# A change to a kernel

A Trainium2 kernel in raw Bass. Each change is traced through the code before it is run; then its result is given, and at the end why.

## The inputs

From the reference program:

~~~python
D_MODEL = 1024
BATCH = 1
SEQ = 256
DEPTH = 2
CHUNK = 64
HEAD_DIM = 64
D_POOL = D_MODEL // 4
POOL_WINDOWS = (2, 4, 8, 16)
N_POOL_GROUPS = len(POOL_WINDOWS)
POOL_GROUP = D_POOL // N_POOL_GROUPS
D_CHUNK = 3 * D_MODEL // 8
N_CHUNK_HEADS = D_CHUNK // HEAD_DIM
LEFT_CHUNKS = 8
BAND = (LEFT_CHUNKS + 1) * CHUNK
REL_CLIP = 128
D_SB = D_MODEL - D_POOL - D_CHUNK
N_SB_HEADS = D_SB // HEAD_DIM
SB_BLOCK = 128
D_IN = D_POOL + 3 * D_CHUNK + 3 * D_SB
D_FF = ((8 * D_MODEL // 3 + 127) // 128) * 128
N_EXPERTS = 8
TOP_K = 2
D_FF_EXPERT = D_FF
N_DENSE = (DEPTH + 1) // 2
N_MOE = DEPTH // 2
ALPHA = (2.0 * DEPTH) ** 0.25
BETA = (8.0 * DEPTH) ** -0.25
LN_EPS = 1e-5
RMS_EPS = 1e-6
NEG_INF = -1e30
GRID_W = 64
BLOCK = 128
NA_HEADS = 8
NA_ROW_K = 8
NA_COL_K = 16
SW_Q_HEADS = 8
SW_KV_HEADS = 2
SW_WINDOW = 128
DIFF_HEADS = 4
N_BRANCH = 3
BRANCH_W = 512
D_FF_2 = 2816
ROPE_THETA = 10000.0
EPS = 1e-6
NEG = -1e30
A_W = NA_HEADS * HEAD_DIM
B_QW = SW_Q_HEADS * HEAD_DIM
def setup_inputs(seed=0):
    out = dict(first_inputs(seed))
    for name, value in second_inputs(seed + 1).items():
        if name != "x":
            out[name + "_2"] = value
    return out
def setup_inputs(seed=0):
    import zlib
    import numpy as np
    out = dict(_drawn_inputs(seed))
    spreads = {}
    factors = {'pool_scale': 3.155, 'sw_sink_2': 8.0, 'diff_lambda_k1_2': 4.998, 'ffn2_post_g_2': 2.706}
    for name, (base, spread) in spreads.items():
        noise = np.random.default_rng([zlib.crc32(name.encode()), seed]).standard_normal(out[name].shape)
        drawn = base * np.exp(spread * noise) if base else spread * noise
        out[name] = __import__('jax').numpy.asarray(drawn.astype(out[name].dtype))
    for name, factor in factors.items():
        out[name] = (out[name] * factor).astype(out[name].dtype)
    return out
~~~

## The kernel

This version passes the check below. Parts that the changes do not touch are left out, as marked.

~~~python
import math
from contextlib import ExitStack
import numpy as np
import concourse.bass as bass
from concourse import mybir
F32 = mybir.dt.float32
F32R = mybir.dt.float32r
BF16 = mybir.dt.bfloat16
ALU = mybir.AluOpType
ACT = mybir.ActivationFunctionType
AX_X = mybir.AxisListType.X
P = 128
D = 1024
S = 256
TT = S // P
KD = D // P
HD = 64
N_LAYERS = 2
FF = 2816
FCH = 256
N_FCH = FF // FCH
N_EXPERTS = 8
CHUNK_HEADS = 6
SB_HEADS = 6
NA_HEADS = 8
# ... lines 26 to 30 left out
D_IN = 2560
REL_CLIP = 128
NA_ROWS = 4
GRID_W = 64
# ... lines 35 to 38 left out
SCALE = 1.0 / math.sqrt(HD)
POOL_WINDOWS = (2, 4, 8, 16)
QA, KA, VA, QB, KB, QC, KC, VC, GL = 0, 512, 1024, 1536, 2048, 2304, 2816, 3328, 3840
# ... lines 42 to 65 left out
class Chunk:
    def __init__(self, half, rest):
        self.half, self.rest = half, rest
    def at(self, base):
        return self.half * 2 + (self.rest + base)
    def turns(self, first):
        return self.half + (self.rest // 2 + first)
    def next(self, n=1):
        return Chunk(self.half, self.rest + n)
# ... lines 75 to 77 left out
def program(nc, a, out):
    with ExitStack() as ctx:
        def sb(name, shape, dt=F32):
            return ctx.enter_context(nc.sbuf_tensor(name, shape, dt))
        def sem(name):
            return ctx.enter_context(nc.semaphore(name))
        raw_a = sb("raw_a", [P, 2, 4096])
# ... lines 85 to 99 left out
        sc = sb("sc", [P, 2, TT, S])
        pT = sb("pT", [P, 2, TT, S])
        bias = sb("bias", [P, 2, TT, S])
        mask = sb("mask", [P, TT, S])
# ... lines 104 to 134 left out
        zcol = stat[:, 144:145]
        acc = ctx.enter_context(nc.psum_tensor("acc", [P, 4, 512], F32))
# ... lines 137 to 142 stand in the diff
        s_xin = sem("s_xin")
        s_al = [sem("s_al0"), sem("s_al1")]
        s_bl = sem("s_bl")
        s_ahi = sem("s_ahi")
        s_alo = sem("s_alo")
        s_aused = sem("s_aused")
# ... lines 149 to 151 left out
        s_pp = sem("s_pp")
        s_ppa = sem("s_ppa")
        s_ppv = sem("s_ppv")
        s_acc = sem("s_acc")
# ... lines 156 to 169 left out
        s_pool = sem("s_pool")
# ... lines 171 to 178 stand in the diff
        s_pv = sem("s_pv")
        s_o = sem("s_o")
        s_biasl = [sem("s_biasl0"), sem("s_biasl1")]
        s_bias = sem("s_bias")
# ... lines 183 to 188 stand in the diff
        s_plb = sem("s_plb")
# ... lines 190 to 212 left out
        GAINS = gain_rows()
        block = ctx.enter_context(nc.Block())
        def wide(w, cols, n=512):
            return w.rearrange("(k p) n -> p k n", p=P)[:, :, cols:cols + n]
        def ffn_walk(eng, experts, a_side, b_side, head, tail, final=False):
            head()
            if experts == 1:
                turns = (N_FCH - 1) // 2 - final
                with eng.Fori(0, turns) as i:
                    for r in range(2):
                        both(a_side, b_side, Chunk(i, r), 0, i * 2 + (r + 1), 0, i * 2 + r)
                if final:
                    for r in range(2):
                        both(a_side, b_side, Chunk(turns, r), 0, turns * 2 + r + 1, 0, turns * 2 + r)
                tail(Chunk((N_FCH - 1) // 2, 0), 0, N_FCH - 1)
                return
            def pair(ep, last):
                base = ep * N_FCH
                with eng.Fori(0, (N_FCH - 1) // 2) as i:
                    for r in range(2):
                        both(a_side, b_side, Chunk(i + base, r), ep * 2, i * 2 + (r + 1), ep * 2, i * 2 + r)
                both(a_side, b_side, Chunk(base + 5, 0), ep * 2 + 1, 0, ep * 2, N_FCH - 1)
                with eng.Fori(0, (N_FCH - 1) // 2) as i:
                    for r in range(2):
                        both(a_side, b_side, Chunk(i + base + 5, 1 + r), ep * 2 + 1, i * 2 + (r + 1),
                             ep * 2 + 1, i * 2 + r)
                if not last:
                    both(a_side, b_side, Chunk(base + 10, 1), ep * 2 + 2, 0, ep * 2 + 1, N_FCH - 1)
            with eng.Fori(0, experts // 2 - 1) as ep:
                pair(ep, False)
            pair(experts // 2 - 1, True)
            tail(Chunk((experts // 2) * N_FCH - 1, 1), experts - 1, N_FCH - 1)
# ... lines 245 to 248 left out
        def _(sp):
            n = Tally()
            sp.dma_start(x[:, :, :], a["x"][0].rearrange("(t p) d -> p t d", p=P)).then_inc(s_xin, 16)
            n["b"] = 1
            def weight(src, k, cols):
                slot = n["a"] % 2
                if n["a"] >= 2:
                    sp.wait_ge(s_alo, n["a"] - 1)
                dst = raw_a[:, slot, 0:k * cols].rearrange("p (k n) -> p k n", k=k)
                for j in range(2):
                    sp.dma_start(dst[:, j * k // 2:(j + 1) * k // 2, :], src[:, j * k // 2:(j + 1) * k // 2, :]) \
                      .then_inc(s_al[slot], 16)
                n["a"] += 1
            def ffn(wg, wu, wd, experts, f0g, f0u):
                a0, b0 = n["a"], n["b"]
                def side_a(c, e, j):
                    slot = (a0 + c.rest) % 2
                    sp.wait_ge(s_alo, c.at(a0 - 1))
                    for g, (w, f0) in enumerate(((wg, f0g), (wu, f0u))):
                        v = w[bass.ds(e * D, D), bass.ds(j * FCH + f0, FCH)]
                        sp.dma_start(raw_a[:, slot, g * 2048:(g + 1) * 2048].rearrange("p (k n) -> p k n", k=KD),
                                     v.rearrange("(k p) n -> p k n", p=P)).then_inc(s_al[slot], 16)
                def side_b(c, e, j):
                    sp.wait_ge(s_blo, c.at(b0))
                    v = wd[bass.ds(e * FF + j * FCH, FCH), :]
                    sp.dma_start(raw_b[:, :].rearrange("p (k n) -> p k n", k=2),
                                 v.rearrange("(k p) n -> p k n", p=P)).then_inc(s_bl, 16)
                ffn_walk(sp, experts, side_a, side_b, lambda: side_a(Chunk(0, 0), 0, 0), side_b)
                n["a"] += experts * N_FCH
                n["b"] += experts * N_FCH
            for i in range(N_LAYERS):
                for j in range(D_IN // 512):
                    weight(wide(a["w_in"][i], 512 * j), KD, 512)
                for j in range(2):
                    weight(wide(a["w_out"][i], 512 * j), KD, 512)
                if i == 0:
                    ffn(a["ffn_wg"][0], a["ffn_wu"][0], a["ffn_wd"][0], 1, 0, 0)
                else:
                    ffn(a["moe_wg"][0].rearrange("e d f -> (e d) f"), a["moe_wu"][0].rearrange("e d f -> (e d) f"),
                        a["moe_wd"][0].rearrange("e f d -> (e f) d"), N_EXPERTS, 0, 0)
            for l in range(N_LAYERS):
                ffn(a["ffn1_w_gu_2"][l], a["ffn1_w_gu_2"][l], a["ffn1_w_down_2"][l], 1, 0, FF)
                w = a["w_in_2"][l]
                for br, cols in enumerate((((QA, 512), (KA, 512), (VA, 512)), ((QB, 512), (KB, 256)),
                                           ((QC, 512), (KC, 512), (VC, 512)))):
                    for c0, width in cols:
                        weight(wide(w, c0, width), KD, width)
                    for j in range(2):
                        weight(wide(w, GL + 1024 * br + 512 * j), KD, 512)
                    weight(a["w_branch_2"][l, br].rearrange("(k p) n -> p k n", p=P), 4, 1024)
                for j in range(2):
                    weight(wide(a["w_out_2"][l], 512 * j), KD, 512)
                ffn(a["ffn2_w_gu_2"][l], a["ffn2_w_gu_2"][l], a["ffn2_w_down_2"][l], 1, 0, FF)
            sp.wait_ge(s_x, 2 * N_LAYERS + 3 * N_LAYERS)
            sp.dma_start(out[0].rearrange("(t p) d -> p t d", p=P), x[:, :, :]).then_inc(s_out, 16)
            sp.wait_ge(s_out, 16)
        @block.tensor
        def _(pe):
# ... lines 307 to 376 left out
                def gate_up(c, e, j):
                    slot = (a0 + c.rest) % 2
                    pe.wait_ge(s_alo, c.at(a0 + 1))
                    if c.rest == 0:
                        wait_pp()
                    else:
                        pe.wait_ge(s_ppv, c.half * 4 + (2 * c.rest + ppv0))
                    wh = hi_a[:, slot, :].rearrange("p (g k n) -> p g k n", g=2, k=KD)
                    wl = lo_a[:, slot, :].rearrange("p (g k n) -> p g k n", g=2, k=KD)
                    for tt in range(TT):
                        for k in range(KD):
                            ts = slice(tt * P, (tt + 1) * P)
                            mm = split3(pp[:, tt, :], uT_hi[:, k, ts], uT_lo[:, k, ts], wh[:, :, k, :],
                                        wl[:, :, k, :], k == 0, k == KD - 1)
                        mm.then_inc(s_pp, 1)
# ... lines 392 to 414 left out
                def side_b(c, e, j):
                    down(c, False)
                    turn(c.next())
# ... lines 418 to 430 left out
            def attention(kind, q0, k0, v0, maps):
# ... lines 432 to 452 left out
                def pt(it):
                    I = i0 + it
                    if I >= 2:
                        pe.wait_ge(s_pte, I - 1)
                    if kind == "diff":
# ... lines 458 to 464 stand in the diff
                            mm = nc.tensor.transpose(acc[:, 2 + I % 2, kt * S + tt * P:kt * S + (tt + 1) * P],
                                                     w[:, tt, kt * P:(kt + 1) * P], ident[:, :])
                    mm.then_inc(s_pt, 1)
                def pv(it):
                    I = i0 + it
# ... lines 470 to 503 left out
                pv(items - 1)
                n["map"] += maps
# ... lines 506 to 511 stand in the diff
                if n["acc"]:
                    pe.wait_ge(s_accfree, n["acc"])
# ... lines 514 to 560 left out
            for l in range(N_LAYERS):
# ... lines 562 to 582 left out
                ffn(1, l + 1 == N_LAYERS)
        @block.scalar
# ... lines 585 to 598 stand in the diff
                for g in range(groups):
                    n["g"] += 1
                    act.wait_ge(s_tps, n["g"])
# ... lines 602 to 633 stand in the diff
                        act.wait_ge(s_pp, c.half * 4 + (2 * c.rest + tt + 1 + pp0))
                        nc.scalar.activation(rows[:, tt, 0:FCH], pp[:, tt, 0:FCH], ACT.Silu).then_inc(s_ppa, 1)
                def down_side(c):
                    act.wait_ge(s_tps, c.at(g0 + 1))
                    nc.scalar.activation(hT_hi[:, 0:2, :].rearrange("p k s -> p (k s)"), tp[:, (g0 + c.rest) % 2, :],
                                         ACT.Copy).then_inc(s_thi, 1)
                    act.wait_ge(s_bl, c.half * 32 + 16 * (c.rest + b0))
# ... lines 641 to 657 stand in the diff
                n["g"] += k
                n["pp"] += 2 * k
            def squares(srcs, final=None):
                for k, (src, col, b) in enumerate(srcs):
# ... lines 662 to 669 left out
                    nc.scalar.activation(scratch, src, ACT.Square, bias=b, accum_out=ss[:, col:col + 1]) \
                      .then_inc(s_ss, 1)
# ... lines 672 to 678 stand in the diff
                                                accum_out=psums[:, M % 4, tt:tt + 1])
                if kind == "sw":
                    h = m // 2 + 4 * (m % 2)
# ... lines 682 to 701 stand in the diff
                n["m0"], n["i0"] = n["map"], n["item"]
                def pair():
# ... lines 704 to 706 left out
                      .then_inc(s_qkT, 1)
# ... lines 708 to 715 stand in the diff
                    I = n["i0"] + it
# ... lines 717 to 737 left out
                act.wait_ge(s_nmean, n["nmean"])
# ... lines 739 to 744 stand in the diff
            for i in range(N_LAYERS):
# ... lines 746 to 751 left out
# ... lines 752 to 762 stand in the diff
                    n["pp"] += 2
                ffn(N_EXPERTS if i == 1 else 1)
# ... lines 765 to 768 left out
            for l in range(N_LAYERS):
# ... lines 770 to 782 left out
                nc.scalar.activation(lam_e[:, :], lam_s[:, :], ACT.Exp).then_inc(s_lame, 1)
                pre()
                for br, (kind, cols) in enumerate((("na", ((0, 512), (512, 512), (1024, 512))),
                                                   ("sw", ((0, 512), (512, 256))),
                                                   ("diff", ((0, 512), (512, 512), (1024, 512))))):
                    for c0, width in cols:
# ... lines 789 to 808 stand in the diff
        def _(dve):
            n = Tally()
            def link(ins):
                n["dve"] += 1
                ins.then_inc(s_dve, 1)
                dve.wait_ge(s_dve, n["dve"])
            def signal(s):
                dve.sem_inc(s, 1)
            def lo_chunk_a():
                slot = n["a"] % 2
                n["a"] += 1
                dve.wait_ge(s_ahi, n["a"])
                nc.vector.tensor_tensor(lo_a[:, slot, :], raw_a[:, slot, :], hi_a[:, slot, :].bitcast(F32),
                                        ALU.subtract).then_inc(s_alo, 1)
            def lo_groups(hi, lo, groups):
                for g in range(groups):
# ... lines 825 to 827 left out
                    nc.vector.tensor_tensor(lo[:, 2 * g:2 * g + 2, :].rearrange("p k s -> p (k s)"),
                                            tp[:, (n["g"] - 1) % 2, :],
# ... lines 830 to 839 stand in the diff
# ... lines 840 to 844 left out
# ... lines 845 to 851 stand in the diff
                    nc.vector.tensor_tensor(lo_a[:, slot, :], raw_a[:, slot, :], hi_a[:, slot, :].bitcast(F32),
                                            ALU.subtract).then_inc(s_alo, 1)
                def hidden(c, e):
                    for tt in range(TT):
                        dve.wait_ge(s_ppa, c.half * 4 + (2 * c.rest + tt + 1 + ppa0))
                        o, s, u = rows[:, tt, FCH:2 * FCH], rows[:, tt, 0:FCH], pp[:, tt, FCH:2 * FCH]
                        if experts == 1:
                            ins = nc.vector.tensor_tensor(o, s, u, ALU.mult)
                        else:
                            ins = nc.vector.scalar_tensor_tensor(out=o, in0=s, scalar=gates[:, tt, bass.ds(e, 1)],
                                                                 in1=u, op0=ALU.mult, op1=ALU.mult)
                        ins.then_inc(s_ppv, 1)
                def down_side(c):
                    dve.wait_ge(s_thi, c.at(hi0 + 1))
                    nc.vector.tensor_tensor(hT_lo[:, 0:2, :].rearrange("p k s -> p (k s)"), tp[:, (g0 + c.rest) % 2, :],
                                            hT_hi[:, 0:2, :].rearrange("p k s -> p (k s)").bitcast(F32),
                                            ALU.subtract).then_inc(s_tlo, 1)
                    dve.wait_ge(s_bhi, c.at(b0 + 1))
# ... lines 870 to 881 stand in the diff
# ... lines 882 to 886 left out
            def layer_norm():
                n["acc"] += 1
                dve.wait_ge(s_acc, n["acc"])
# ... lines 890 to 906 left out
            def rows_ready():
                signal(s_rows)
            def attention(kind, maps, dst, width):
# ... lines 910 to 913 left out
                def scores(m):
# ... lines 915 to 924 left out
                    else:
                        add = mask[:, :, :]
                    if kind == "diff":
                        ins = nc.vector.tensor_scalar(s_o_, s_in, SCALE, None, ALU.mult)
                    else:
                        ins = nc.vector.scalar_tensor_tensor(out=s_o_, in0=s_in, scalar=SCALE, in1=add, op0=ALU.mult,
                                                             op1=ALU.add)
                    link(ins)
                    signal(s_sc)
# ... lines 934 to 948 stand in the diff
                        link(nc.vector.tensor_reduce(negmax[:, M % 4, :], s_o_, AX_X, ALU.max, negate=True))
                        nc.vector.tensor_scalar(negmax[:, M % 4, :], negmax[:, M % 4, :], nsink[:, h:h + 1], None,
                                                ALU.min).then_inc(s_nm, 1)
# ... lines 952 to 960 stand in the diff
                        link(nc.vector.reciprocal(rsum[:, (M + k) % 4, :], psums[:, (M + k) % 4, :]))
                    link(nc.vector.tensor_scalar(rsum[:, (M + 1) % 4, :], rsum[:, (M + 1) % 4, :], nlam, None,
# ... lines 963 to 971 left out
                def output(it):
                    I, M = i0 + it, m0 + it
# ... lines 974 to 983 left out
                    else:
# ... lines 985 to 988 left out
                        ins = nc.vector.tensor_tensor(o, src, rsum[:, M % 4, :].unsqueeze(2).to_broadcast([P, TT, vw]),
                                                      ALU.mult)
                    ins.then_inc(s_o, 1)
                if not biased and kind != "diff":
                    n["maskl"] += 1
                    dve.wait_ge(s_mask, 16 * mask_index[kind][n["layer"]])
                for m in range(per):
# ... lines 996 to 1001 stand in the diff
                            scores(per * (it + 1) + m)
                        if kind == "diff":
# ... lines 1004 to 1010 stand in the diff
# ... lines 1011 to 1013 left out
            def rotate(width, regroup):
                heads = width // HD
# ... lines 1016 to 1043 left out
            signal(s_rows)
# ... lines 1045 to 1050 stand in the diff
                n["layer"] = i
# ... lines 1052 to 1071 left out
                for tt in range(TT):
                    for k, (c0, c1) in enumerate(((0, 256), (256, 640), (640, 1024))):
                        link(nc.vector.scalar_tensor_tensor(out=t[:, tt, c0:c1], in0=t[:, tt, c0:c1],
                                                            scalar=rstd[:, tt * 3 + k:tt * 3 + k + 1],
                                                            in1=vec[:, slot, c0:c1], op0=ALU.mult, op1=ALU.mult))
                signal(s_vecused)
# ... lines 1078 to 1087 stand in the diff
                    for tt in range(TT):
# ... lines 1089 to 1117 left out
            for l in range(N_LAYERS):
# ... lines 1119 to 1158 left out
                for br, (kind, cols) in enumerate((("na", ((0, 512), (512, 512), (1024, 512))),
# ... lines 1160 to 1185 left out
                        signal(s_vecused)
# ... lines 1187 to 1193 stand in the diff
                            ins = nc.vector.tensor_tensor(rows[:, tt, 1536 + 512 * j:2048 + 512 * j], pp[:, tt, :],
# ... lines 1195 to 1197 left out
                        signal(s_merge)
# ... lines 1199 to 1207 stand in the diff
                    for tt in range(TT):
                        gate = rows[:, tt, 1536:2560].rearrange("p (h c) -> p h c", h=2)
                        o = (merged if br == 0 else t)[:, tt, :].rearrange("p (h c) -> p h c", h=2)
                        link(nc.vector.tensor_tensor(o, gate, acc[:, 2 * tt:2 * tt + 2, :], ALU.mult))
# ... lines 1212 to 1223 stand in the diff
        def _(g):
            n = Tally()
            def link(ins):
                n["pool"] += 1
                ins.then_inc(s_pool, 1)
                g.wait_ge(s_pool, n["pool"])
# ... lines 1230 to 1248 left out
            def load_mask(which):
                if n["maskused"]:
# ... lines 1251 to 1257 stand in the diff
                        g.wait_ge(s_biasused, n["bl"] - 1)
                    load(h, n["bl"] % 2)
                    n["bl"] += 1
                start(0)
                for h in range(heads):
# ... lines 1263 to 1272 stand in the diff
                g.wait_ge(s_sum, n["sum"])
                nc.gpsimd.tensor_scalar(nmean, sm, -1.0 / D, None, ALU.mult).then_inc(s_nmean, 1)
# ... lines 1275 to 1280 stand in the diff
            g.dma_start(rt[:, :].rearrange("p (k e) -> p k e", k=KD),
# ... lines 1282 to 1297 left out
            for i in range(N_LAYERS):
                g.dma_start(pool_w[:, :, :], a["pool_w"][i].rearrange("g c d -> c g d")).then_inc(s_pw, 16)
                load_mask(0)
# ... lines 1301 to 1307 stand in the diff
                n["maskused"] += 1
# ... lines 1309 to 1313 left out
            for l in range(N_LAYERS):
                rms(2, [(0, 2, D, RMS_EPS)])
                load_gain()
# ... lines 1317 to 1336 stand in the diff
                n["sum"] += 1
# ... lines 1338 to 1368 left out
~~~

## The check

Each version is built for the chip and then run in the instruction-level simulator with its race detector on. The run must end, and the outputs must be finite and agree with the reference within bounds. A version can fail by a data race, a semaphore race, a deadlock, NaN or inf, wrong values, a read of memory that it has not written, or a refusal by the build. The simulator fills memory that was never written with NaN and refuses most reads of bytes that still belong to an earlier tile.

## Change 1, to the kernel above

~~~diff
--- before.py
+++ after.py
@@ -137,6 +137,7 @@
         pp = ctx.enter_context(nc.psum_tensor("pp", [P, TT, 512], F32))
         tp = ctx.enter_context(nc.psum_tensor("tp", [P, 2, 512], F32))
         ext1 = nc.dram_tensor("chunk_bias_rows", [12, 511], F32, kind="Internal").ap()
+        na_bias = nc.dram_tensor("na_bias", [NA_HEADS, S, S], F32, kind="Internal").ap()
         ext2 = nc.dram_tensor("na_bias_rows", [112, 127], F32, kind="Internal").ap()
         s_const = sem("s_const")
         s_zero = sem("s_zero")
@@ -171,8 +172,9 @@
         s_qk = sem("s_qk")
         s_sc = sem("s_sc")
         s_nm = sem("s_nm")
-        s_ln = sem("s_ln")
+        s_keep = sem("s_keep")
         s_exp = sem("s_exp")
+        s_sbw = sem("s_sbw")
         s_comb = sem("s_comb")
         s_pt = sem("s_pt")
         s_pte = sem("s_pte")
@@ -183,6 +185,8 @@
         s_biasused = sem("s_biasused")
         s_mask = sem("s_mask")
         s_maskused = sem("s_maskused")
+        s_nbld = [sem("s_nbld0"), sem("s_nbld1")]
+        s_nbst = [sem("s_nbst0"), sem("s_nbst1")]
         s_ext = sem("s_ext")
         s_pw = sem("s_pw")
         s_pla = sem("s_pla")
@@ -458,7 +462,12 @@
                         pe.wait_ge(s_comb, n["comb"] + it + 1)
                         w = bias[:, it % 2, :, :]
                     else:
-                        pe.wait_ge(s_exp, m0 + it + 1)
+                        if kind == "sb":
+                            n["sbw"] += 1
+                            pe.wait_ge(s_sbw, n["sbw"])
+                        else:
+                            n["exp"] += 1
+                            pe.wait_ge(s_exp, n["exp"])
                         w = sc[:, (m0 + it) % 2, :, :]
                     for kt in range(2):
                         for tt in range(TT):
@@ -506,6 +515,7 @@
                 n["item"] += items
                 if kind == "diff":
                     n["comb"] += items
+                    n["exp"] += maps
                 pe.wait_ge(s_o, n["item"])
             def pooling():
                 pe.wait_ge(s_pw, 32 + 16 * n["plc"])
@@ -585,14 +595,13 @@
         def _(act):
             n = Tally()
             landed = [0, 0]
-            used = []
             n["b"] = n["bu"] = 1
-            def hi_chunk_a():
+            def hi_chunk_a(freed=None):
                 slot = n["a"] % 2
                 landed[slot] += 32
                 act.wait_ge(s_al[slot], landed[slot])
-                if n["a"] >= 2:
-                    act.wait_ge(*used[n["a"] - 2])
+                if freed:
+                    act.wait_ge(*freed)
                 nc.scalar.activation(hi_a[:, slot, :], raw_a[:, slot, :], ACT.Copy).then_inc(s_ahi, 1)
                 n["a"] += 1
             def hi_groups(dst, groups):
@@ -602,32 +611,25 @@
                     nc.scalar.activation(dst[:, 2 * g:2 * g + 2, :].rearrange("p k s -> p (k s)"),
                                          tp[:, (n["g"] - 1) % 2, :], ACT.Copy).then_inc(s_thi, 1)
             def project_copy(c0, width=512):
-                hi_chunk_a()
                 act.wait_ge(s_pp, n["pp"] + 1)
                 nc.scalar.activation(rows[:, 0, c0:c0 + width], pp[:, 0, 0:width], ACT.Copy).then_inc(s_ppa, 2)
                 n["pp"] += 2
-                used.append((s_pp, n["pp"]))
-            def out_chunks(chunks):
-                for j in range(chunks):
-                    hi_chunk_a()
-                    if j + 1 < chunks:
-                        n["aused"] += 1
-                        used.append((s_aused, n["aused"]))
-                    else:
-                        used.append((s_acc, n["acc"] + 1))
+                hi_chunk_a((s_pp, n["pp"]))
+            def out_chunk(last):
+                if last:
+                    hi_chunk_a((s_acc, n["acc"] + 1))
+                else:
+                    n["aused"] += 1
+                    hi_chunk_a((s_aused, n["aused"]))
             def ffn(experts, final=False):
                 a1, b0, g0, pp0, bu0 = n["a"], n["b"], n["g"], n["pp"], n["bu"]
                 last = experts * N_FCH - 1
                 base = list(landed)
                 def hi_next(c):
-                    if final and isinstance(c.half, int) and c.at(0) == last:
+                    if final and isinstance(c.half, int) and c.at(0) >= last - 1:
                         return
                     slot = (a1 + c.rest) % 2
                     act.wait_ge(s_al[slot], c.turns(0) * 32 + (base[slot] + 32))
-                    if c.rest == 0:
-                        act.wait_ge(*used[-1])
-                    else:
-                        act.wait_ge(s_pp, c.half * 4 + (2 * c.rest + pp0))
                     nc.scalar.activation(hi_a[:, slot, :], raw_a[:, slot, :], ACT.Copy).then_inc(s_ahi, 1)
                 def silu(c):
                     for tt in range(TT):
@@ -641,17 +643,16 @@
                     act.wait_ge(s_bused, c.at(bu0))
                     nc.scalar.activation(hi_b[:, :], raw_b[:, :], ACT.Copy).then_inc(s_bhi, 1)
                 def head():
+                    silu(Chunk(0, 0))
                     hi_next(Chunk(0, 0))
-                    silu(Chunk(0, 0))
                 def body_a(c, e, j):
                     down_side(Chunk(c.half, c.rest - 1))
+                    silu(c)
                     hi_next(c)
-                    silu(c)
                 ffn_walk(act, experts, body_a, lambda c, e, j: None, head, lambda c, e, j: down_side(c), final)
                 k = experts * N_FCH
                 for c in range(k):
                     landed[(a1 + c) % 2] += 32
-                    used.append((s_pp, pp0 + 2 * (c + 1)))
                 n["bu"] += k - 1
                 n["a"] += k
                 n["b"] += k
@@ -672,7 +673,8 @@
                     n["ss"] += 1
             def soft_exp(m, kind):
                 M = n["m0"] + m
-                act.wait_ge(s_nm, M + 1)
+                n["nm"] += 1
+                act.wait_ge(s_nm, n["nm"])
                 for tt in range(TT):
                     last = nc.scalar.activation(sc[:, M % 2, tt, :], sc[:, M % 2, tt, :], ACT.Exp,
                                                 bias=negmax[:, M % 4, tt:tt + 1],
@@ -682,20 +684,12 @@
                     last = nc.scalar.activation(esink[:, M % 4, :], negmax[:, M % 4, :], ACT.Exp,
                                                 bias=sink[:, h:h + 1])
                 last.then_inc(s_exp, 1)
-            def sb_log(m):
+            def sb_sigmoids(m):
                 M = n["m0"] + m
                 act.wait_ge(s_sc, M + 1)
-                z, w = sc[:, M % 2, :, :], bias[:, m % 2, :, :]
-                nc.scalar.activation(w, z, ACT.Abs).then_inc(s_ln, 1)
-                act.wait_ge(s_ln, n["ln"] + 1)
-                nc.scalar.activation(w, w, ACT.Exp, scale=-1.0).then_inc(s_ln, 1)
-                act.wait_ge(s_ln, n["ln"] + 2)
-                nc.scalar.activation(w, w, ACT.Ln, bias=1.0).then_inc(s_ln, 1)
-                n["ln"] += 3
-            def sb_exp(m):
-                M = n["m0"] + m
-                act.wait_ge(s_nm, M + 1)
-                nc.scalar.activation(sc[:, M % 2, :, :], sc[:, M % 2, :, :], ACT.Exp).then_inc(s_exp, 1)
+                z = sc[:, M % 2, :, :]
+                nc.scalar.activation(bias[:, m % 2, :, :], z, ACT.Sigmoid, scale=-1.0)
+                nc.scalar.activation(z, z, ACT.Sigmoid).then_inc(s_keep, 1)
             def attention(kind, maps):
                 items = maps // 2 if kind == "diff" else maps
                 per = maps // items
@@ -708,8 +702,7 @@
                     n["qkT"] += 1
                 def soften(m):
                     if kind == "sb":
-                        sb_log(m)
-                        sb_exp(m)
+                        sb_sigmoids(m)
                     else:
                         soft_exp(m, kind)
                 def copy_pT(it):
@@ -739,6 +732,7 @@
             act.wait_ge(s_zero, 3)
             act.wait_ge(s_const, 48)
             hi_chunk_a()
+            hi_chunk_a()
             act.wait_ge(s_rt, 16)
             nc.scalar.activation(rt_hi[:, :], rt[:, :], ACT.Copy).then_inc(s_rhi, 1)
             act.wait_ge(s_ext, 64)
@@ -752,11 +746,12 @@
                 squares([(t[:, tt, c0:c1], tt * 3 + k, 0.0) for tt in range(TT)
                          for k, (c0, c1) in enumerate(((0, 256), (256, 640), (640, 1024)))])
                 hi_groups(uT_hi, 4)
-                out_chunks(2)
-                n["acc"] += 1
+                out_chunk(False)
                 wait_nmean()
                 squares([(x[:, tt, :], tt, nmean[:, tt:tt + 1]) for tt in range(TT)])
                 hi_groups(uT_hi, 4)
+                out_chunk(True)
+                n["acc"] += 1
                 if i == 1:
                     act.wait_ge(s_rnt, 1)
                     nc.scalar.activation(logit[:, :, :], logit[:, :, :], ACT.Exp).then_inc(s_rex, 1)
@@ -789,20 +784,22 @@
                         project_copy(c0, width)
                     attention(kind, 8)
                     for j in range(2):
-                        hi_chunk_a()
                         n["pp"] += 2
                         n["gl"] += 1
                         act.wait_ge(s_merge, n["gl"])
-                        used.append((s_pp, n["pp"]))
                         g = rows[:, :, 1536 + 512 * j:2048 + 512 * j]
                         nc.scalar.activation(g, g, ACT.Sigmoid).then_inc(s_ppa, 2)
+                        hi_chunk_a((s_pp, n["pp"]))
                     hi_groups(hT_hi, 2)
-                    out_chunks(1)
+                    out_chunk(True)
                     n["acc"] += 1
                 hi_groups(uT_hi, 4)
-                out_chunks(2)
+                out_chunk(False)
                 post()
+                n["acc"] -= 1
                 pre()
+                out_chunk(True)
+                n["acc"] += 1
                 ffn(1, l + 1 == N_LAYERS)
                 post()
         @block.vector
@@ -830,10 +827,10 @@
                                             hi[:, 2 * g:2 * g + 2, :].rearrange("p k s -> p (k s)").bitcast(F32),
                                             ALU.subtract).then_inc(s_tlo, 1)
             def project_copy(c0, width=512):
-                lo_chunk_a()
                 n["pp"] += 2
                 dve.wait_ge(s_pp, n["pp"])
                 nc.vector.tensor_copy(rows[:, 1, c0:c0 + width], pp[:, 1, 0:width]).then_inc(s_ppv, 2)
+                lo_chunk_a()
             def gain():
                 slot = n["vec"] % 2
                 dve.wait_ge(s_vec[slot], 16 * (n["vec"] // 2 + 1))
@@ -845,7 +842,7 @@
             def ffn(experts, final=False):
                 a1, b0, g0, hi0, ppa0 = n["a"], n["b"], n["g"], n["thi"], n["ppa"]
                 def lo_next(c):
-                    if final and isinstance(c.half, int) and c.at(0) == N_FCH - 1:
+                    if final and isinstance(c.half, int) and c.at(0) >= N_FCH - 2:
                         return
                     slot = (a1 + c.rest) % 2
                     dve.wait_ge(s_ahi, c.at(a1 + 1))
@@ -870,12 +867,12 @@
                     nc.vector.tensor_tensor(lo_b[:, :], raw_b[:, :], hi_b[:, :].bitcast(F32),
                                             ALU.subtract).then_inc(s_blo, 1)
                 def head():
+                    hidden(Chunk(0, 0), 0)
                     lo_next(Chunk(0, 0))
-                    hidden(Chunk(0, 0), 0)
                 def body_a(c, e, j):
                     down_side(Chunk(c.half, c.rest - 1))
+                    hidden(c, e)
                     lo_next(c)
-                    hidden(c, e)
                 ffn_walk(dve, experts, body_a, lambda c, e, j: None, head, lambda c, e, j: down_side(c), final)
                 k = experts * N_FCH
                 n["a"] += k
@@ -934,15 +931,6 @@
                     if biased:
                         signal(s_biasused)
                     if kind == "sb":
-                        w = bias[:, m % 2, :, :]
-                        n["ln"] += 3
-                        dve.wait_ge(s_ln, n["ln"])
-                        link(nc.vector.scalar_tensor_tensor(out=w, in0=s_o_, scalar=0.0, in1=w, op0=ALU.max,
-                                                            op1=ALU.add))
-                        for tt in range(TT):
-                            link(nc.vector.tensor_tensor_scan(w[:, tt, ::-1], w[:, tt, ::-1],
-                                                              zcol.to_broadcast([P, S]), 0.0, ALU.add, ALU.add))
-                        nc.vector.tensor_tensor(s_o_, s_o_, w, ALU.subtract).then_inc(s_nm, 1)
                         return
                     if kind == "sw":
                         h = m // 2 + 4 * (m % 2)
@@ -952,9 +940,21 @@
                     else:
                         nc.vector.tensor_reduce(negmax[:, M % 4, :], s_o_, AX_X, ALU.max, negate=True) \
                           .then_inc(s_nm, 1)
+                def stick(m):
+                    M = m0 + m
+                    keep, w = bias[:, m % 2, :, :], sc[:, M % 2, :, :]
+                    n["keep"] += 1
+                    dve.wait_ge(s_keep, n["keep"])
+                    for tt in range(TT):
+                        ins = nc.vector.tensor_tensor_scan(keep[:, tt, ::-1], keep[:, tt, ::-1],
+                                                           zcol.to_broadcast([P, S]), 1.0, ALU.mult, ALU.add)
+                        if tt:
+                            link(ins)
+                    nc.vector.tensor_tensor(w[:, :, 0:S - 1], w[:, :, 0:S - 1], keep[:, :, 1:S], ALU.mult) \
+                      .then_inc(s_sbw, 1)
                 def combine(it):
                     M = m0 + 2 * it
-                    dve.wait_ge(s_exp, M + 2)
+                    dve.wait_ge(s_exp, n["exp"] + 2 * it + 2)
                     if i0 + it >= 2:
                         dve.wait_ge(s_pt, i0 + it - 1)
                     for k in range(2):
@@ -996,6 +996,8 @@
                     scores(m)
                 if kind == "diff":
                     combine(0)
+                if kind == "sb":
+                    stick(0)
                 for it in range(items):
                     if it + 1 < items:
                         for m in range(per):
@@ -1004,7 +1006,11 @@
                             combine(it + 1)
                     if it >= 1:
                         output(it - 1)
+                    if kind == "sb" and it + 1 < items:
+                        stick(it + 1)
                 output(items - 1)
+                if kind != "sb":
+                    n["exp"] += maps
                 n["map"] += maps
                 n["item"] += items
                 dve.wait_ge(s_o, n["item"])
@@ -1045,6 +1051,7 @@
             signal(s_blo)
             dve.wait_ge(s_ext, 64)
             lo_chunk_a()
+            lo_chunk_a()
             dve.wait_ge(s_rhi, 1)
             nc.vector.tensor_tensor(rt_lo[:, :], rt[:, :], rt_hi[:, :].bitcast(F32), ALU.subtract).then_inc(s_rlo, 1)
             for i in range(N_LAYERS):
@@ -1078,10 +1085,10 @@
                 rows_ready()
                 lo_groups(uT_hi, uT_lo, 4)
                 lo_chunk_a()
-                lo_chunk_a()
                 layer_norm()
                 rows_ready()
                 lo_groups(uT_hi, uT_lo, 4)
+                lo_chunk_a()
                 if i == 1:
                     n["pp"] += 2
                     dve.wait_ge(s_pp, n["pp"])
@@ -1187,7 +1194,6 @@
                     rows_ready()
                     slot = gain()
                     for j in range(2):
-                        lo_chunk_a()
                         for tt in range(TT):
                             n["pp"] += 1
                             dve.wait_ge(s_pp, n["pp"])
@@ -1199,9 +1205,9 @@
                         signal(s_ppv)
                         signal(s_ppv)
                         n["ppa"] += 2
+                        lo_chunk_a()
                     signal(s_vecused)
                     lo_groups(hT_hi, hT_lo, 2)
-                    lo_chunk_a()
                     n["acc"] += 1
                     dve.wait_ge(s_acc, n["acc"])
                     dve.wait_ge(s_ppa, n["ppa"])
@@ -1212,12 +1218,14 @@
                         if br:
                             link(nc.vector.tensor_tensor(merged[:, tt, :], merged[:, tt, :], t[:, tt, :], ALU.add))
                     signal(s_accfree)
-                rows_ready()
+                    if br == 2:
+                        rows_ready()
+                    lo_chunk_a()
                 lo_groups(uT_hi, uT_lo, 4)
-                lo_chunk_a()
                 lo_chunk_a()
                 post()
                 pre()
+                lo_chunk_a()
                 ffn(1, l + 1 == N_LAYERS)
                 post()
         @block.gpsimd
@@ -1251,7 +1259,7 @@
                     g.wait_ge(s_maskused, n["maskused"])
                 g.dma_start(mask[:, :, :], a["c_masks"][which].rearrange("(t p) k -> p t k", p=P)).then_inc(s_mask, 16)
                 n["mask"] += 1
-            def biases(load, heads, per_load):
+            def biases(load, heads, masked=True):
                 g.wait_ge(s_mask, 16 * n["mask"])
                 def start(h):
                     if n["bl"] >= 2:
@@ -1263,10 +1271,13 @@
                     if h + 1 < heads:
                         start(h + 1)
                     k = n["bias"]
-                    n["landed%d" % (k % 2)] += per_load
+                    n["landed%d" % (k % 2)] += 16
                     g.wait_ge(s_biasl[k % 2], n["landed%d" % (k % 2)])
-                    nc.gpsimd.tensor_tensor(bias[:, k % 2, :, :], bias[:, k % 2, :, :], mask[:, :, :], ALU.add) \
-                      .then_inc(s_bias, 1)
+                    if masked:
+                        nc.gpsimd.tensor_tensor(bias[:, k % 2, :, :], bias[:, k % 2, :, :], mask[:, :, :], ALU.add) \
+                          .then_inc(s_bias, 1)
+                    else:
+                        g.sem_inc(s_bias, 1)
                     n["bias"] += 1
             def layer_norm():
                 n["sum"] += 1
@@ -1275,6 +1286,13 @@
                 rms(2, [(0, 2, D, LN_EPS)])
                 load_gain()
                 load_gain()
+            def store_bias(h):
+                slot = h % 2
+                g.wait_ge(s_nbld[slot], 64 * (n["nb_n%d" % slot] + 1))
+                n["nb_n%d" % slot] += 1
+                link(nc.gpsimd.tensor_tensor(bias[:, slot, :, :], bias[:, slot, :, :], mask[:, :, :], ALU.add))
+                g.dma_start(na_bias[h].rearrange("(t p) k -> p t k", p=P), bias[:, slot, :, :]) \
+                 .then_inc(s_nbst[slot], 16)
             g.dma_start(ident[:, :], a["c_ident"]).then_inc(s_const, 16)
             g.dma_start(rope[:, :, :, :], a["c_rope"].rearrange("c (t p) d -> p c t d", p=P)).then_inc(s_const, 16)
             g.dma_start(earlier[:, :], a["c_earlier"]).then_inc(s_const, 16)
@@ -1301,7 +1319,7 @@
                 def chunk_bias(h, slot):
                     src = bass.AP(ext1.tensor, (i * CHUNK_HEADS + h) * 511, [[1, P], [P, TT], [1, S]])
                     g.dma_start(bias[:, slot, :, :], src).then_inc(s_biasl[slot], 16)
-                biases(chunk_bias, CHUNK_HEADS, 16)
+                biases(chunk_bias, CHUNK_HEADS)
                 load_gain()
                 g.wait_ge(s_bias, n["bias"])
                 load_mask(1)
@@ -1317,20 +1335,34 @@
                 for k, name in enumerate(("q1", "k1", "q2", "k2")):
                     g.dma_start(lam4[:, k, :], row_bcast(a["diff_lambda_%s_2" % name][l])).then_inc(s_lam, 16)
                 g.dma_start(sink[:, :], row_bcast(a["sw_sink_2"][l])).then_inc(s_lam, 16)
+                load_mask(2)
+                g.wait_ge(s_mask, 16 * n["mask"])
+                for h in range(NA_HEADS):
+                    slot = h % 2
+                    if h >= 2:
+                        n["nb_st%d" % slot] += 16
+                        g.wait_ge(s_nbst[slot], n["nb_st%d" % slot])
+                    for r in range(NA_ROWS):
+                        src = bass.AP(ext2.tensor, ((l * NA_HEADS + h) * 7 + r) * 127,
+                                      [[1, GRID_W], [127, NA_ROWS], [1, GRID_W]])
+                        dst = bias[64 * (r % 2):64 * (r % 2) + 64, slot, r // 2, :]
+                        g.dma_start(dst.rearrange("p (a b) -> p a b", a=NA_ROWS), src).then_inc(s_nbld[slot], 16)
+                    n["nb_ld%d" % slot] += 64
+                    if h >= 1:
+                        store_bias(h - 1)
+                store_bias(NA_HEADS - 1)
+                for slot in range(2):
+                    n["nb_st%d" % slot] += 16
+                    g.wait_ge(s_nbst[slot], n["nb_st%d" % slot])
+                load_mask(3)
                 rms(2, [(0, 2, D, RMS_EPS)], 0.5)
                 load_gain()
                 rms(2, [(0, 2, D, RMS_EPS)])
                 load_gain()
-                load_mask(2)
-                def na_bias(h, slot):
-                    for r in range(NA_ROWS):
-                        src = bass.AP(ext2.tensor, ((l * NA_HEADS + h) * 7 + r) * 127,
-                                      [[1, GRID_W], [127, NA_ROWS], [1, GRID_W]])
-                        dst = bias[64 * (r % 2):64 * (r % 2) + 64, slot, r // 2, :]
-                        g.dma_start(dst.rearrange("p (a b) -> p a b", a=NA_ROWS), src).then_inc(s_biasl[slot], 16)
-                biases(na_bias, NA_HEADS, 64)
-                g.wait_ge(s_bias, n["bias"])
-                load_mask(3)
+                def load_na(h, slot):
+                    g.dma_start(bias[:, slot, :, :], na_bias[h].rearrange("(t p) k -> p t k", p=P)) \
+                     .then_inc(s_biasl[slot], 16)
+                biases(load_na, NA_HEADS, masked=False)
                 n["maskused"] += 1
                 load_gain()
                 load_gain()
~~~

### Trace

1. Hunks in order.
- Adds DRAM `na_bias` [8,256,256].
- Drops `s_ln`. Adds `s_keep`, `s_sbw`, `s_nbld[2]`, `s_nbst[2]`.
- PE `pt`: waits `s_sbw` for sb, and for chunk, na and sw `s_exp` by the own tally `n["exp"]`; diff adds `maps`.
- ACT: `hi_chunk_a(freed)`, `project_copy`, `out_chunk` and `ffn` now prepare weight chunks two ahead in `hi_a` (slot = index mod 2).
- ACT: `soft_exp` waits `s_nm` by the own tally; `sb_sigmoids` writes `bias` and `sc`.
- ACT: prologue takes two chunks; `out_chunk` calls are spread over the layers.
- DVE: the same shift for `lo_a`; new `stick`; `combine` waits by `n["exp"]`; prologue takes two chunks; `rows_ready` only at `br == 2`.
- GpSimd: `biases` gains `masked`; new `store_bias`; na bias built once per layer, stored and reloaded; `load_mask(3)` moved earlier.

2. The na bias path. For one layer, slot 0 carries h = 0, 2, 4, 6. `store_bias` waits `s_nbld` 64, 128, 192, 256, four loads of 16 each. Reloading the slot waits `s_nbst` 16, 32, 48, and the final loop waits 64, so all four stores have landed. `link` waits for the add before the store is issued. `load_na` is issued after the last `s_nbst` wait, on the same sequencer, so the DRAM read follows a full completion count, which is the ordering the Trainium skill's DMA page asks for. Layer 1's stores follow `g.wait_ge(s_biasl...)` for every layer 0 load. This path closes.

3. The sb path. Is the algebra kept? `keep` = sigmoid(-z); the reversed scan computes state = keep·state + 0 from 1.0, so `keep[j]` is the product over k ≥ j. The final multiply takes `keep[:, :, 1:S]` into `w[:, :, 0:S-1]`, and the last column stays sigmoid(z). That equals exp(z − the inclusive sum of softplus). A strongly negative z gives keep 1 and weight 0, finite.

4. sb order. DVE runs scores(0), stick(0), scores(1), stick(1), scores(2), output(0), stick(2). stick(2) needs `s_keep`, whose ACT instruction itself waits only for `s_sc` from scores(2). `s_sbw` comes from the last multiply, after both scans; the link on tt = 1 covers tt = 0 in a FIFO engine. The guard in `scores` for reuse of `sc` lies in left-out lines.

5. Tallies. `s_exp` now rises only for chunk, na, sw and diff. PE adds one per item, or `maps` for diff; DVE adds `maps` for kinds other than sb. `s_nm` is likewise left to the non-sb kinds, and ACT counts in `soft_exp`. These agree.

6. Weight chunks before the first ffn. Layer 0: `w_in` = chunks 0–4, `w_out` = 5–6, ffn = 7–17, layer 1 `w_in` starts at 18. The prologue takes 0, 1. Five `project_copy` calls take 2–6, each after `s_pp` shows that both row tiles of the chunk two back are done. `out_chunk(False)` takes 7 and `out_chunk(True)` takes 8, freed by `s_aused` and `s_acc`. So ffn starts with a1 = 9, and `hi_next(c)` prepares ffn chunk c + 2.

7. Overwrite question: `hi_next(c)` writes the slot of ffn chunk c. `silu(c)` has just waited for `s_pp` of both row tiles of c, and DVE's `hidden(c)` waits for `s_ppa`. No overwrite of live weights there.

8. Can the raw data for chunk c + 2 always arrive? The definition of `both` is left out; `body_a` using `c.rest - 1` for `down_side`, and the j arguments, show that the A side gets the next chunk and the B side the current one. SP therefore issues a0; a1, b0; a2, b1; and so on. Middle trip, c = 4: `hi_next(4)` needs a6, issued after b4. b4 waits `s_blo` for lo_b(3), made in `down_side(3)`, which stands earlier in the same `body_a(4)`. That is satisfied.

9. Last trips of the layer 0 ffn, N_FCH = 11, `turns` = 5. The loop's last B call is b9 with a10. Then `tail(Chunk(5, 0), ...)` issues b10, and only after `ffn` returns does SP reach `weight(...)` for chunk 18.
- `body_a(9)` is the i = 4, r = 0 trip: c = Chunk(4, 1). `hi_next` has slot (9 + 1) mod 2 = 0. The base, after chunks 0, 2, 4, 6, 8, is 160. The wait is 4·32 + 160 + 32 = 320 on `s_al[0]`.
- Loads on slot 0 through ffn's last even chunk, 16, give 9·32 = 288. 320 therefore needs chunk 18, the next layer's first `w_in` chunk.
- `final` is false here, so no early return applies.

10. What must SP pass to issue chunk 18? b10 first: `sp.wait_ge(s_blo, c.at(b0))`, with half 5, rest 0, b0 = 1, gives 11. The printed `signal(s_blo)` gives 1, and each lo_b adds 1, so 11 requires lo_b(0) to lo_b(9). The exact count hardly matters: `raw_b[:, :]` has one buffer, so b10 cannot be loaded before lo_b(9) has read b9.

11. Who makes lo_b(9)? DVE `down_side(9)`, in `body_a(10)`. It waits `s_thi` and `s_bhi` from ACT's `down_side(9)`, also in `body_a(10)`. ACT is still inside `body_a(9)`, stopped at `act.wait_ge(s_al[slot], ...)`. DVE is stopped too, in `lo_next(9)`, on `s_ahi`. The cycle is ACT → chunk 18 load → SP at b10 → lo_b(9) → DVE and ACT `down_side(9)` → ACT `body_a(9)`.

12. Did the one-ahead version meet this? There `hi_next(10)` took chunk 18, in `body_a(10)` after `down_side(9)`, so b10 could be issued. The shift to two ahead moved that wait before the work it depends on. No other queue loads chunk 18; the only A weight loads printed are SP's.

13. Could a fault show earlier? The prologue, layer 0 attention and the first nine ffn trips show none in the printed lines. The cycle does not depend on timing: ACT, DVE and SP each execute their waits in order. The forecast is a hang near the end of the first layer's ffn, with ACT waiting for 320 on `s_al[0]` at 288.

Verdict before the run: it deadlocks (chance of passing: 4 in 100).

### Result

The version deadlocked.

~~~text
DeadlockException: Deadlock detected!
simulate(): machine quiescent with 10 timeline(s) still parked — deadlock:
  Core 0: SP waits for DVE, DVE waits for ACT, ACT waits for SP.
  The program has branches, so an instruction said to be still to come may never run.
  Core 0: SP is stuck at I-121 (DMACopy, kernel.py:278): s_blo (Sem110) is 10 and must be >= 11. DVE I-10008 (TensorTensor, kernel.py:867) adds 1 on each pass of its loop, and DVE is stuck in that loop at I-10022; 28 more instructions would add to it.
  Core 0: DVE is stuck at I-10022 (TensorTensor, kernel.py:849): s_ahi (Sem106) is 18 and must be >= 19. ACT I-8195 (Activation, kernel.py:633) adds 1 on each pass of its loop, and ACT is stuck in that loop at I-8195; 70 more instructions would add to it.
  Core 0: ACT is stuck at I-8195 (Activation, kernel.py:633): s_al0 (Sem103) is 288 and must be >= 320. SP I-123 (DMACopy, kernel.py:263) would add 16, but comes 1 instruction after I-121, where SP is stuck; 69 more instructions would add to it.
  Core 0: PL is stuck at I-12371 (TensorScalarPtr, kernel.py:1285): s_sum (Sem123) is 1 and must be >= 2. DVE I-10054 (EventSemaphore, just before k
~~~

## Trying a fix

Steps 9 to 11 found it: SP lacks `s_blo` 11 (at 10), DVE `s_ahi` 19 (at 18), ACT `s_al0` 320 (at 288). SP must issue each next section's first A chunk before the last B chunk; mending SP covers every ffn hand-over. The PL line is cut.

~~~diff
--- before.py
+++ after.py
@@ -255,4 +255,8 @@
             sp.dma_start(x[:, :, :], a["x"][0].rearrange("(t p) d -> p t d", p=P)).then_inc(s_xin, 16)
             n["b"] = 1
+            held = []
+            def release():
+                while held:
+                    held.pop()()
             def weight(src, k, cols):
                 slot = n["a"] % 2
@@ -264,4 +268,5 @@
                       .then_inc(s_al[slot], 16)
                 n["a"] += 1
+                release()
             def ffn(wg, wu, wd, experts, f0g, f0u):
                 a0, b0 = n["a"], n["b"]
@@ -278,5 +283,9 @@
                     sp.dma_start(raw_b[:, :].rearrange("p (k n) -> p k n", k=2),
                                  v.rearrange("(k p) n -> p k n", p=P)).then_inc(s_bl, 16)
-                ffn_walk(sp, experts, side_a, side_b, lambda: side_a(Chunk(0, 0), 0, 0), side_b)
+                def head():
+                    side_a(Chunk(0, 0), 0, 0)
+                    release()
+                ffn_walk(sp, experts, side_a, side_b, head,
+                         lambda c, e, j: held.append(lambda: side_b(c, e, j)))
                 n["a"] += experts * N_FCH
                 n["b"] += experts * N_FCH
@@ -304,4 +313,5 @@
                     weight(wide(a["w_out_2"][l], 512 * j), KD, 512)
                 ffn(a["ffn2_w_gu_2"][l], a["ffn2_w_gu_2"][l], a["ffn2_w_down_2"][l], 1, 0, FF)
+            release()
             sp.wait_ge(s_x, 2 * N_LAYERS + 3 * N_LAYERS)
             sp.dma_start(out[0].rearrange("(t p) d -> p t d", p=P), x[:, :, :]).then_inc(s_out, 16)
~~~

Chunk 18 now goes out before b10 and waits only for the lo part of chunk 16, made in an earlier trip. ACT reaches 320, then `down_side(9)` frees b10. The same order holds into a following ffn, and the last ffn's B chunk is released before the wait on `s_x`. Counts and slots stay unchanged. The risk is a second fault beyond the first ffn, in the stick-breaking or stored bias path or in left-out lines. Chance of passing: 82 in 100.

The patched version passed the check.

The run confirms that SP no longer stands at b10 before chunk 18, and that the later hand-overs end; it was not run on a chip. The patch cures the fault and keeps the two-ahead preparation; it gives up only issuing the last B load before the next A load. "SP must issue" is too strong: ACT and DVE could instead leave `hi_next(9)` and `lo_next(9)` to `body_a(10)`, after `down_side(9)`.

## Why change 1 failed

The deciding rule comes from the code: each queue meets its waits in order, so a load must not stand behind a wait whose release lies beyond the consumer of that load. In the kernel before the change the SP order was safe, because `hi_next(10)` took chunk 18 after `down_side(9)`. The Trainium skill's page on debugging hangs lists unsatisfiable semaphore waits as a cause, so a chip would hang too (not run).

The trace in hindsight. The forecast of a deadlock was right, and steps 9 to 11 decided it. DVE's `s_ahi` at 18, which the trace did not give, fits nine earlier chunks plus `hi_next(0)` to `hi_next(8)`.

Step 6 counts five `project_copy` calls in a layer whose calls are left out, and step 8 infers `both` from its callers; the reported values agree with both. Step 2 closes the na path without tracing earlier readers and writers of `bias`, and step 4 leaves the reuse of `sc` to left-out lines. The failing run did not settle those, but the patched version keeps both paths and passed the simulator's check. The trace named no second fault, and none showed.

To carry over. When consumers of a shared double buffer are moved one chunk further ahead, check that the loading queue issues that chunk before any load whose wait needs work the consumer does later, above all in the last trips, where the next chunk belongs to the following phase.
